# A change to a kernel

A Trainium2 kernel in Tile. Each change is traced through the code before it is run; then its result is given, and at the end why.

## The inputs

From the reference program:

~~~python
D_MODEL = 1024
BATCH = 1
SEQ = 512
DEPTH = 2
GRID_W = 64
CTX_LEN = 256
EPS = 1e-6
RET_HEADS = 4
RET_DK = 64
RET_DV = 128
RET_CHUNK = 128
RET_DECAY_EXP = (5.0, 7.0, 9.0, 11.0)
RET_ROPE_BASE = 10000.0
POOL_GROUPS = 4
POOL_GW = 128
POOL_WINDOWS = (2, 4, 8, 16)
ATT_HEADS = 8
ATT_KV_HEADS = 2
ATT_HD = 64
ATT_WINDOW = 128
ATT_BLOCK = 128
ROPE_BASE = 10000.0
MLP_HIDDEN = 4 * D_MODEL
N_BRANCH = 3
RET_QK_W = RET_HEADS * RET_DK
RET_V_W = RET_HEADS * RET_DV
ATT_Q_W = ATT_HEADS * ATT_HD
ATT_KV_W = ATT_KV_HEADS * ATT_HD
POOL_W = POOL_GROUPS * POOL_GW
CTX_SIDE_SIZES = (RET_QK_W, RET_V_W, ATT_KV_W, ATT_KV_W)
QUERY_SIDE_SIZES = (RET_QK_W, RET_V_W, ATT_Q_W, POOL_W, N_BRANCH * D_MODEL)
IN_SIZES = CTX_SIDE_SIZES + QUERY_SIDE_SIZES
CTX_SIDE_COLS = sum(CTX_SIDE_SIZES)
IN_COLS = sum(IN_SIZES)
kernel_name = 'hybrid_retention_pool_swa_dit_block'
F32 = jnp.float32
_drawn_inputs = setup_inputs
def setup_inputs(seed: int = 0) -> dict:
    key = jax.random.key(seed)
    ks = jax.random.split(key, 21)
    def nrm(k, shape, fan_in):
        return jax.random.normal(k, shape, F32) * fan_in ** -0.5
    def near_one(k, shape):
        return 1.0 + 0.02 * jax.random.normal(k, shape, F32)
    return {
        'x': jax.random.normal(ks[0], (BATCH, SEQ, D_MODEL), F32),
        'c': jax.random.normal(ks[1], (BATCH, D_MODEL), F32),
        'ctx': jax.random.normal(ks[2], (BATCH, CTX_LEN, D_MODEL), F32),
        'c_ctx': jax.random.normal(ks[3], (D_MODEL,), F32),
        'norm1_w': near_one(ks[4], (DEPTH, D_MODEL)),
        'norm2_w': near_one(ks[5], (DEPTH, D_MODEL)),
        'ada_w': nrm(ks[6], (DEPTH, D_MODEL, 6 * D_MODEL), D_MODEL),
        'ada_b': 0.02 * jax.random.normal(ks[7], (DEPTH, 6 * D_MODEL), F32),
        'w_in': nrm(ks[8], (DEPTH, D_MODEL, IN_COLS), D_MODEL),
        'ret_decay': jnp.asarray(RET_DECAY_EXP, F32)[None, None, :]
                     + 0.1 * jax.random.normal(ks[9], (DEPTH, 2, RET_HEADS), F32),
        'pool_w': nrm(ks[10], (DEPTH, POOL_GROUPS, POOL_GW, POOL_GW), POOL_GW),
        'pool_scale': near_one(ks[11], (DEPTH, POOL_W)),
        'q_norm_w': near_one(ks[12], (DEPTH, ATT_HD)),
        'k_norm_w': near_one(ks[13], (DEPTH, ATT_HD)),
        'attn_sink': 0.5 * jax.random.normal(ks[14], (DEPTH, ATT_HEADS), F32),
        'w_ret_out': nrm(ks[15], (DEPTH, RET_V_W, D_MODEL), RET_V_W),
        'w_pool_out': nrm(ks[16], (DEPTH, POOL_W, D_MODEL), POOL_W),
        'w_attn_out': nrm(ks[17], (DEPTH, ATT_Q_W, D_MODEL), ATT_Q_W),
        'w_out': nrm(ks[18], (DEPTH, D_MODEL, D_MODEL), D_MODEL),
        'w_mlp1': nrm(ks[19], (DEPTH, D_MODEL, MLP_HIDDEN), D_MODEL),
        'w_mlp2': nrm(ks[20], (DEPTH, MLP_HIDDEN, D_MODEL), MLP_HIDDEN),
    }
def setup_inputs(seed=0):
    import zlib
    import numpy as np
    out = dict(_drawn_inputs(seed))
    spreads = {}
    factors = {'norm1_w': 3.853,
     'pool_scale': 7.291,
     'q_norm_w': 8.0,
     'k_norm_w': 8.0,
     'attn_sink': 8.0,
     'norm2_w': 8.0}
    for name, (base, spread) in spreads.items():
        noise = np.random.default_rng([zlib.crc32(name.encode()), seed]).standard_normal(out[name].shape)
        drawn = base * np.exp(spread * noise) if base else spread * noise
        out[name] = __import__('jax').numpy.asarray(drawn.astype(out[name].dtype))
    for name, factor in factors.items():
        out[name] = (out[name] * factor).astype(out[name].dtype)
    return out
~~~

## The kernel

This version passes the check below. Parts that the changes do not touch are left out, as marked.

~~~python
import math
from collections import deque
from contextlib import ExitStack
import concourse.bass as bass
import concourse.tile as tile
from concourse import mybir
from concourse._compat import with_exitstack
F32 = mybir.dt.float32
F32R = mybir.dt.float32r
I32 = mybir.dt.int32
AF = mybir.ActivationFunctionType
ALU = mybir.AluOpType
AX = mybir.AxisListType
PSUM = bass.MemoryType.PSUM
P = 128
DM = 1024
KT = DM // P
SEQ = 512
NCTX = 256
TOK = SEQ + NCTX
NLT = SEQ // P
NT = TOK // P
DEPTH = 2
EPS = 1e-6
HID = 4096
# ... lines 26 to 31 stand in the diff
for _n, _w in (("ident", 128), ("mask", 640), ("rcos", 128), ("rsin", 128), ("idx", 4), ("recl", 32), ("recr", 32),
               ("relp", 128), ("reln", 128), ("mge", 128), ("mle", 128), ("acos", 256), ("asin", 256)):
    if _n == "relp":
        NKEEP = _o
    CST[_n] = (_o, _w)
    _o += _w
NCST = _o
@with_exitstack
def kernel_body(
    ctx: ExitStack,
    tc: tile.TileContext,
    x: bass.AP,
    c: bass.AP,
    cx: bass.AP,
    c_ctx: bass.AP,
# ... lines 47 to 62 left out
    w_mlp2: bass.AP,
    cst: bass.AP,
    out: bass.AP,
):
    nc = tc.nc
    V, A, T = nc.vector, nc.scalar, nc.tensor
    const = ctx.enter_context(tc.tile_pool(name="const", bufs=1))
    big = ctx.enter_context(tc.tile_pool(name="big", bufs=11))
    wp = ctx.enter_context(tc.tile_pool(name="wp", bufs=3))
    def bigt(name, dt=F32):
        return big.tile([P, 4, TOK], dt, name=name, tag="big")
    def flat(t):
        return t.rearrange("p a b -> p (a b)")
    class Weights:
        def __init__(self):
            self.plan = []
            self.raw = {}
            self.sp = {}
            self.bg = deque()
# ... lines 82 to 99 stand in the diff
                i = self.ns
# ... lines 101 to 114 stand in the diff
                    half = key[0] == "out" or key[0] in ("m1", "m2") and key[1] == 0
# ... lines 116 to 121 stand in the diff
        def tick(self):
            if self.bg:
# ... lines 124 to 130 stand in the diff
            self.dma(i + 3)
            self.split(i + 2)
            self.i += 1
            k, n = src.shape[1], src.shape[2]
            return tuple(t[:, : k * n].rearrange("p (k n) -> p k n", k=k) for t in self.sp.pop(i))
    W = Weights()
    def wslab(w, r0, nk, c0, n):
        return w[r0 : r0 + nk * P, c0 : c0 + n].rearrange("(k p) n -> p k n", p=P)
    G2 = (4, 6)
    T1 = ((C_RK, C_RV), (C_RV + 256, C_RQ))
    T2 = ((C_RG, C_RG + 256, C_AK, C_AQ, C_AQ + 256, 0, 1, 2, 3), (C_RG, C_RG + 256, C_AK, 3, 2, C_AQ, C_AQ + 256, 1, 0))
    PAIRS = ((0, 1), (2, 3), (4, 5))
    MJ = (2, 3)
    MG = ((((0, 256), (256, 256)), ((512, 256),)), (((0, 256),), ((256, 256),)))
    NG = (((0, 1, 2, 3), (4, 5)), ((0, 1), (2, 3)))
    def bslab(l, b, ft):
        w = (w_ret_out, w_pool_out, w_attn_out)[b][l][:, ft * P : (ft + 1) * P]
        if b < 2:
            return w.rearrange("(k p) n -> p k n", p=P)
        v = w.rearrange("(s g d) n -> s d g n", s=2, d=64)
        return (v[0], v[1])
    def t1_kper(l, pr):
        return 2 if l == 0 and pr == T1[0] else 4
    def tslots(l, key, cb, kh):
        W.add((key, l, cb, kh), wslab(w_in[l], kh * 512, 4, cb, 256))
# ... lines 156 to 161 stand in the diff
            if 0 < ch < 7:
                o.append(("m2", ch - 1, mlp2_groups(l, ch - 1)[0]))
        if l == 0:
            o += [("m2", 6, g) for g in NG[0]]
        else:
            o.append(("m2", 6, mlp2_groups(l, 6)[0]))
        return o
    for l in range(DEPTH):
        for pr in T1:
            kp = t1_kper(l, pr)
            for s in range(KT // kp):
                for cb in pr:
                    W.add(("t", l, cb, s), wslab(w_in[l], s * kp * P, kp, cb, 256))
        for cb in T2[l]:
            if cb < 4:
                W.add(("pu", l, cb), wslab(w_in[l], 0, 8, C_PU + cb * P, P))
            else:
                for kh in range(2):
                    tslots(l, "t", cb, kh)
        for b in range(3):
            for ft in range(G2[l] if b == 2 else 0):
                W.add(("gate", l, b, ft), wslab(w_in[l], 0, 8, C_GT + b * DM + ft * P, P))
            for ft in range(KT):
                if b < 2 or ft >= G2[l]:
                    W.add(("gate", l, b, ft), wslab(w_in[l], 0, 8, C_GT + b * DM + ft * P, P))
                W.add(("br", l, b, ft), bslab(l, b, ft))
        for gr in NG[l]:
            for cb in range(2):
# ... lines 190 to 196 stand in the diff
                for cb in range(2):
                    for kq in range(4 if o[1] == 6 else 2):
                        W.add(("m2", l, o[1], o[2], cb, kq), wslab(w_mlp2[l], o[1] * CHUNK + kq * 256, 2, cb * 512, 512))
    ident = const.tile([P, P], F32, name="ident")
    K = const.tile([P, NKEEP - P], F32, name="K")
    def C(n):
        o, w = CST[n]
        return K[:, o - P : o - P + w]
    sel = const.tile([P, 33], F32, name="sel")
    lgs = const.tile([P, DEPTH, 8], F32, name="lgs")
    cT = const.tile([P, KT, 32], F32, name="cT")
    cols = [const.tile([P, 4, KT, 2], F32, name=f"cols{l}") for l in range(DEPTH)]
    wcol = [const.tile([P, 68], F32, name=f"wcol{l}") for l in range(DEPTH)]
    Dm = const.tile([P, 4, P], F32, name="Dm")
# ... lines 211 to 219 left out
    grow = [tc.dram_tile([2, 2, DM], F32, name=f"grow{l}") for l in range(DEPTH)]
    xs = tc.dram_tile([SEQ, DM], F32, name="xs")
    def rsqrt(dst, v, n, pool):
        t = pool.tile([P, 8 if n <= 8 else 48], F32, name="rsq_t", tag="rsq_t" if n <= 8 else "rsq_T")[:, :n]
        vh = pool.tile([P, 8 if n <= 8 else 48], F32, name="rsq_v", tag="rsq_v" if n <= 8 else "rsq_V")[:, :n]
        V.tensor_scalar(out=dst.bitcast(I32), in0=v.bitcast(I32), scalar1=1, scalar2=None, op0=ALU.logical_shift_right)
        V.tensor_scalar(out=dst.bitcast(I32), in0=dst.bitcast(I32), scalar1=-1.0, scalar2=float(0x5F3759DF), op0=ALU.mult, op1=ALU.add)
        V.tensor_scalar(out=vh, in0=v, scalar1=-0.5, scalar2=None, op0=ALU.mult)
        for _ in range(3):
            V.tensor_tensor(out=t, in0=dst, in1=dst, op=ALU.mult)
            V.tensor_tensor(out=t, in0=t, in1=vh, op=ALU.mult)
            V.scalar_tensor_tensor(out=dst, in0=t, scalar=1.5, in1=dst, op0=ALU.add, op1=ALU.mult)
    def mm3(ps, ah, al, bh, bl, first, last, **kw):
        T.matmul(ps, ah, bh, start=first, stop=False, **kw)
        T.matmul(ps, ah, bl, start=False, stop=False, **kw)
        T.matmul(ps, al, bh, start=False, stop=last, **kw)
    lda = [None]
    E0, E1 = {(3, 0): V, (4, 0): V, (5, 0): V}, A
    def ada_dve(l, v, c0, wk, eng1):
        at = wk.tile([P, DM], F32, name=f"acc{l}{v}{c0}", tag="xn" if l else "jk", bufs=2 if l else 1)
        acc = [at[:, 0:512], at[:, 512:DM]]
        if eng1 is A:
            tm = wk.tile([P, DM], F32, name=f"acm{l}{v}{c0}", tag="xn", bufs=2)
        for s, (rv, ins) in enumerate(ada_load(l, v, c0, 512, nc.gpsimd)):
            lda[0] = getattr(ins, "ins", ins)
            for k in range(4):
                kk = 4 * s + k
                for st, eng in ((0, V), (1, eng1)):
                    w = cT[:, kk, st : st + 1]
                    if eng is A:
                        h = tm[:, 512 * (kk % 2) : 512 * (kk % 2) + 512] if kk else acc[st]
                        A.activation(out=h, in_=rv[:, k, :], func=AF.Copy, scale=w)
                        if kk:
                            nc.gpsimd.tensor_tensor(out=acc[st], in0=acc[st], in1=h, op=ALU.add)
                    elif kk == 0:
                        eng.tensor_scalar(out=acc[st], in0=rv[:, k, :], scalar1=w, scalar2=None, op0=ALU.mult)
                    else:
                        eng.scalar_tensor_tensor(out=acc[st], in0=rv[:, k, :], scalar=w, in1=acc[st], op0=ALU.mult, op1=ALU.add)
            yield None
        return acc
    def ada_load(l, v, c0, n, eng):
        kp = 2048 // n
        for s in range(KT // kp):
            rw = big.tile([P, 6, 512], F32, name=f"adaw{l}{v}{c0}{s}", tag="big")
            rv = rw.rearrange("p a b -> p (a b)")[:, : kp * n].rearrange("p (k n) -> p k n", k=kp)
            yield rv, eng.dma_start(out=rv, in_=wslab(ada_w[l], s * kp * P, kp, v * DM + c0, n))
    def ada(l, v, c0, n, ps_pool, ps_tag, wk, loads=None, eng1=None):
# ... lines 267 to 269 left out
        acc = None
        if eng1 is not None:
            g = ada_dve(l, v, c0, wk, eng1)
            while acc is None:
                try:
                    next(g)
                    yield 1.0
                except StopIteration as e:
                    acc = e.value
        pa = ps_pool.tile([P, 512], F32, name=f"ada{l}{v}{c0}", tag=ps_tag)
        for st in range(2 if acc else 0):
            for g in range(G):
                T.matmul(pa[32 * g : 32 * g + 32, :P], sel[:, 1 - st : 33 - st], acc[st][:, P * g : P * g + P],
                         start=(st == 0), stop=(st == 1 and not gate), skip_group_check=True, tile_position=(0, 32 * g))
        for s, (rv, ins) in enumerate(() if acc else loads or ada_load(l, v, c0, n, nc.gpsimd)):
            lda[0] = getattr(ins, "ins", ins)
            for k in range(kp):
                for g in range(G):
                    T.matmul(pa[32 * g : 32 * g + 32, :P], cT[:, kp * s + k, :], rv[:, k, P * g : P * g + P],
                             start=(s + k == 0), stop=(kp * s + k == KT - 1 and not gate), skip_group_check=True, tile_position=(0, 32 * g))
            yield 1.0
        row = wk.tile([P, P], F32, name=f"adar{l}{v}{c0}", tag="rt", bufs=2)
        if gate:
            for g in range(G):
                o = 16 + 8 * v + c0 // P + g
                T.matmul(pa[32 * g : 32 * g + 32, :P], wcol[l][:, o : o + 1].to_broadcast([P, 32]), ident, start=False, stop=True,
                         skip_group_check=True, tile_position=(0, 32 * g))
# ... lines 297 to 300 left out
        else:
            V.tensor_copy(row[: 32 * G], pa[: 32 * G, :P])
            vi = {0: 0, 1: 1, 3: 2, 4: 3}[v]
            ks = slice(c0 // P, c0 // P + G)
            pt = ps_pool.tile([P, 512], F32, name=f"adat{l}{v}{c0}", tag=ps_tag)
            T.transpose(pt[:, : 32 * G], row[: 32 * G], ident[: 32 * G, : 32 * G])
            dst = cols[l][:, vi, ks, :]
            src = pt[:, : 32 * G].rearrange("p (g q) -> p g q", g=G)[:, :, 0:2]
            bias = wcol[l][:, 16 + 8 * v : 24 + 8 * v][:, ks]
            V.tensor_tensor(out=dst, in0=src, in1=bias.unsqueeze(2).to_broadcast([P, G, 2]), op=ALU.add)
            if v in (1, 4):
                nw = (wcol[l][:, 0:8] if v == 1 else wcol[l][:, 8:16])[:, ks]
                V.scalar_tensor_tensor(out=dst, in0=dst, scalar=1.0, in1=nw.unsqueeze(2).to_broadcast([P, G, 2]), op0=ALU.add, op1=ALU.mult)
        yield 0.5
    def load_rows(l, wk, eng):
        rows = wk.tile([68, P], F32, name=f"lrows{l}", tag="rt", bufs=2)
        for src, r in ((norm1_w, 0), (norm2_w, 8), (ada_b, 16), (pool_scale, 64)):
            n = src.shape[1] // P
            eng.dma_start(out=rows[r : r + n, :], in_=src[l].rearrange("(k p) -> k p", p=P))
# ... lines 320 to 324 left out
    def log_gammas(wk):
        n = DEPTH * 8
        dec, z, u, um, eq = (wk.tile([P, n], F32, name=nm, tag=nm) for nm in ("dec", "z", "u", "um", "eq"))
        lg = lgs.rearrange("p l h -> p (l h)")
        nc.sync.dma_start(out=dec, in_=ret_decay.rearrange("l a b -> (l a b)").partition_broadcast(P))
        A.activation(out=z, in_=dec, func=AF.Exp, scale=-math.log(2.0))
        V.tensor_scalar(out=u, in0=z, scalar1=-1.0, scalar2=1.0, op0=ALU.mult, op1=ALU.add)
        A.activation(out=lg, in_=u, func=AF.Ln)
        V.tensor_scalar(out=um, in0=u, scalar1=1.0, scalar2=-1.0, op0=ALU.subtract, op1=ALU.mult)
        V.tensor_scalar(out=eq, in0=um, scalar1=0.0, scalar2=None, op0=ALU.is_equal)
        V.tensor_tensor(out=um, in0=um, in1=eq, op=ALU.add)
        V.reciprocal(out=um, in_=um)
        V.tensor_tensor(out=um, in0=um, in1=z, op=ALU.mult)
        V.tensor_tensor(out=lg, in0=lg, in1=um, op=ALU.mult)
        V.scalar_tensor_tensor(out=eq, in0=eq, scalar=-1.0, in1=z, op0=ALU.mult, op1=ALU.mult)
        V.tensor_tensor(out=lg, in0=lg, in1=eq, op=ALU.add)
    def mixer_consts(l, wk):
        K2 = wk.tile([P, NCST - NKEEP], F32, name=f"K2{l}", tag="K2", bufs=1)
# ... lines 343 to 349 left out
        V.tensor_scalar(out=nsink, in0=sinkb, scalar1=-1.0, scalar2=None, op0=ALU.mult)
        lg = lgs[:, l, :]
        for h in range(4):
            for d in range(2):
                col = lg[:, 4 * d + h : 4 * d + h + 1]
                A.activation(out=zeta[:, h, d : d + 1], in_=C("idx")[:, d : d + 1], func=AF.Exp, scale=col)
                A.activation(out=xi[:, h, d : d + 1], in_=C("idx")[:, 2 + d : 3 + d], func=AF.Exp, scale=col)
                et = wk.tile([P, P], F32, name=f"et{l}{h}{d}", tag="et")
                A.activation(out=et, in_=C("reln" if d else "relp"), func=AF.Exp, scale=col)
# ... lines 359 to 363 left out
        V.tensor_scalar(out=zeta, in0=zeta, scalar1=0.125, scalar2=None, op0=ALU.mult)
        for d in range(2):
            r = slice(64 * d, 64 * d + 64)
            A.activation(out=gC[r, :], in_=lg[r, 4 * d : 4 * d + 4], func=AF.Exp, scale=128.0)
# ... lines 368 to 371 left out
    def t_multi(specs, xh, xl, nk, kper, n, psp, tag):
        per = 512 // n
        banks = {}
        for s in range(nk // kper):
            for ci, (key, tiles, evict) in enumerate(specs):
                wh, wl = W.next(key + (s,))
                for ti, t in enumerate(tiles):
                    if s == 0 and ti % per == 0:
                        banks[ci, ti // per] = psp.tile([P, 512], F32, name=f"tg{t}", tag=tag)
                    bk = banks[ci, ti // per]
                    ps = bk[:, (ti % per) * n : (ti % per + 1) * n]
# ... lines 383 to 393 left out
    class Banks:
        def __init__(self, es, nm, **tags):
            self.p = {k: es.enter_context(tc.tile_pool(name=f"{nm}_{k}", bufs=b, space=PSUM, reuse_waits="tile")) for k, b in tags.items()}
        def tile(self, shape, dt, name, tag, bufs=None):
            return self.p[tag].tile(shape, dt, name=name, tag=tag)
# ... lines 399 to 421 left out
    def layer(l, u_in):
        last = l == DEPTH - 1
        tiles = list(range(NLT)) if last else list(range(NT))
# ... lines 425 to 428 left out
        ps = Banks(es, f"psn{l}", g=6, r=2)
        wk = es.enter_context(tc.tile_pool(name=f"wk_n{l}", bufs=1, reuse_waits="tile"))
# ... lines 431 to 436 left out
        if l == 0:
# ... lines 438 to 441 left out
            xr_in = [big.tile([P, 3, DM], F32, name=f"x0{q}", tag="big") for q in range(2)]
            xv = [xr_in[t // 3][:, t % 3, :] for t in range(NT)]
# ... lines 444 to 506 left out
        def rope_ret(dst):
            cosb = C("rcos").rearrange("p (t d) -> p t d", t=4)
            sinb = C("rsin").rearrange("p (t d) -> p t d", t=4)
            for t in range(0, 4, 2):
                ta = wk.tile([P, 2, 8, 32], F32, name=f"ra{t}", tag="sq")
                tb = wk.tile([P, 2, 8, 32], F32, name=f"rb{t}", tag="Pt")
                src = dst[:, t : t + 2, :].rearrange("p t (g d) -> p t g d", d=32)
                cb = cosb[:, t : t + 2, :].unsqueeze(2).to_broadcast([P, 2, 8, 32])
# ... lines 515 to 532 left out
        ps = Banks(es, f"psr{l}", g=3, r=5)
        esv = ExitStack()
        wkv = esv.enter_context(tc.tile_pool(name=f"wk_v{l}", bufs=1, reuse_waits="tile"))
        wk = es.enter_context(tc.tile_pool(name=f"wk_r{l}", bufs=1, reuse_waits="tile"))
# ... lines 537 to 544 left out
        def pool_gen(*gs):
            for g in gs:
                wh, wl = W.next(("pu", l, g))
# ... lines 548 to 569 left out
                for s in range(g + 1):
                    st = 1 if s == 0 else 1 << (s - 1)
                    dst = wk.tile([P, 800], F32, name=f"ps{g}{s}", tag=f"pls{s % 2}")
# ... lines 573 to 595 left out
        def ret_gen():
# ... lines 597 to 607 left out
            for i, t in enumerate(CHF):
# ... lines 609 to 614 left out
                if i < 5:
# ... lines 616 to 618 left out
                    else:
                        for h in range(4):
                            hs = slice(h * P, (h + 1) * P)
# ... lines 622 to 627 left out
            for t, pv in ((4, 3), (3, 2), (2, 1), (1, 0)):
                for h in range(4):
                    hs = slice(h * P, (h + 1) * P)
# ... lines 631 to 634 left out
            order = tiles if last else [4, 5, 0, 1, 2, 3]
            st = {}
# ... lines 637 to 664 left out
            def s_y(t):
# ... lines 666 to 670 left out
                sq = wk.tile([P, 4, P], F32, name=f"sq{t}", tag="sq")
# ... lines 672 to 678 left out
                th = wk.tile([P, 512], F32, name=f"thr{t}", tag="sq")
                A.activation(out=th, in_=rg[:, t, :], func=AF.Tanh, scale=0.5)
                V.scalar_tensor_tensor(out=th, in0=th, scalar=1.0, in1=rg[:, t, :], op0=ALU.add, op1=ALU.mult)
                for h in range(4):
                    hs = slice(h * P, (h + 1) * P)
# ... lines 684 to 700 left out
        def head_sums(src, nh, ss, tg):
            n = len(src.shape)
            sq = wk.tile([P, 512], F32, name="sqn", tag=tg, bufs=1)[:, : nh * 64].rearrange("p (h d) -> p h d", d=64)
# ... lines 704 to 711 left out
        def head_rope(src, rs, s, t, tg, eng=V):
# ... lines 713 to 768 left out
        hl = {}
# ... lines 770 to 813 left out
        ps = Banks(es, f"psa{l}", g=3, s=1, m1=2, m2=1)
        wkt = es.enter_context(tc.tile_pool(name=f"wk_t{l}", bufs=2, reuse_waits="tile"))
        wk = es.enter_context(tc.tile_pool(name=f"wk_a{l}", bufs=2, reuse_waits="tile"))
# ... lines 817 to 822 left out
        def to_hilo_att(nm):
            bh, bl = bigt(f"{nm}h{l}", F32R), bigt(f"{nm}l{l}", F32R)
            for t in tiles:
                sl = slice(t * P, (t + 1) * P)
                src = aq[:, t, :].rearrange("p (g i) -> p g i", g=4)
                A.activation(out=bh[:, :, sl], in_=src, func=AF.Copy)
                V.tensor_tensor(out=bl[:, :, sl], in0=src, in1=bh[:, :, sl].bitcast(F32), op=ALU.subtract)
            return bh, bl
        y = [bigt(f"y{l}{q}") for q in range(2)]
        def gate(b, ft, ths):
            gh, gl = W.next(("gate", l, b, ft))
            for (t0, n), th in zip(groups, ths):
                pg = ps.tile([P, 512], F32, name=f"pg{ft}{t0}", tag="g")
                for k in range(KT):
                    mm3(pg[:, :n], gh[:, k, :], gl[:, k, :], xh(k)[:, t0 : t0 + n], xl(k)[:, t0 : t0 + n], k == 0, k == KT - 1)
                    if k % 4 == 3:
                        W.tick()
                        yield 4 * 3 * n / 2400.0
                A.activation(out=th, in_=pg[:, :n], func=AF.Tanh, scale=0.5)
        th2 = []
        def gate2_gen():
            th2.append(flat(bigt(f"th2{l}"))[:, : G2[l] * ntok].rearrange("p (a n) -> p a n", n=ntok))
            for ft in range(G2[l]):
                yield from gate(2, ft, [th2[0][:, ft, t0 : t0 + n] for t0, n in groups])
        def branch_gen(b, mk):
            bh = bl = None
            for ft in range(KT):
                if b == 2 and ft < G2[l]:
                    ths = [th2[0][:, ft, t0 : t0 + n] for t0, n in groups]
                else:
                    ths = [wkt.tile([P, 512], F32, name=f"th{ft}{t0}", tag="th")[:, :n] for t0, n in groups]
                    yield from gate(b, ft, ths)
                if bh is None:
                    bh, bl = mk()
                if b == 2 and ft % 4 == 0:
                    yh[ft // 4] = bigt(f"yh{l}{ft // 4}", F32R)
                    yl[ft // 4] = bigt(f"yl{l}{ft // 4}", F32R)
                ph, pl = W.next(("br", l, b, ft))
                for (t0, n), th in zip(groups, ths):
                    pb = ps.tile([P, 512], F32, name=f"pb{ft}{t0}", tag="g")
                    for k in range(4):
                        mm3(pb[:, :n], ph[:, k, :], pl[:, k, :], bh[:, k, t0 : t0 + n], bl[:, k, t0 : t0 + n], k == 0, k == 3)
                    ysl = y[ft // 4][:, ft % 4, t0 : t0 + n]
                    if b == 0:
                        V.scalar_tensor_tensor(out=ysl, in0=th, scalar=1.0, in1=pb[:, :n], op0=ALU.add, op1=ALU.mult)
                    else:
                        V.scalar_tensor_tensor(out=th, in0=th, scalar=1.0, in1=pb[:, :n], op0=ALU.add, op1=ALU.mult)
                        V.tensor_tensor(out=ysl, in0=ysl, in1=th, op=ALU.add)
                    if b == 2:
                        hs = yh[ft // 4][:, ft % 4, t0 : t0 + n]
                        ls = yl[ft // 4][:, ft % 4, t0 : t0 + n]
                        A.activation(out=hs, in_=ysl, func=AF.Copy, scale=0.5)
                        V.scalar_tensor_tensor(out=ls, in0=ysl, scalar=0.5, in1=hs.bitcast(F32), op0=ALU.mult, op1=ALU.subtract)
                    W.tick()
                    yield 4 * 3 * n / 2400.0
        def att_gen():
            units = []
            for n in qtiles:
                if n >= NLT:
                    blks = [4, 5]
                else:
                    blks = ([n - 1] if n > 0 else []) + [n, 4, 5] + ([n + 1] if n < NLT - 1 else [])
                for p in range(4):
                    units.append((n, p, blks))
            st = {}
            qn = {}
            def prep_q(n, e):
                pt = ps.tile([P, 2, P], F32, name=f"pq{n}{e}", tag="m1")
                for p in range(2):
                    T.transpose(pt[:, p, :], aq[:, n, (2 * e + p) * P : (2 * e + p + 1) * P], ident)
                QS = [wk.tile([P, 2, P], F32R, name=f"QS{n}{e}{v}", tag=f"QS{e}{v}", bufs=1) for v in range(2)]
                for v in range(2):
                    r, o = KV[v], KV[1 - v]
                    A.activation(out=QS[v][r], in_=pt[r], func=AF.Copy)
                    V.tensor_tensor(out=QS[v][o], in0=pt[r], in1=QS[v][r].bitcast(F32), op=ALU.subtract)
                qn[n, e] = QS
            def sA(u):
# ... lines 900 to 903 left out
                nm = wk.tile([P, 2], F32, name=f"nm{n}{p}", tag="nm")
                sm = wk.tile([P, 2], F32, name=f"sm{n}{p}", tag="sm")
                Es = []
                for v in range(2):
                    S = ps.tile([P, 1024], F32, name=f"S{n}{p}{v}", tag="s")
                    runs = []
                    for i, b in enumerate(blks):
                        if runs and blks[i - 1] == b - 1 and b != 4 and (runs[-1][0] * P) // 512 == (i * P) // 512:
                            runs[-1][2] += 1
                        else:
                            runs.append([i, b, 1])
                    for bank in range(2):
                        rs_ = [r for r in runs if (r[0] * P) // 512 == bank]
                        mms = [(r, h) for h in range(2) for r in rs_]
                        for q, ((i, b, m), h) in enumerate(mms):
                            ks = slice(b * P, (b + m) * P)
                            kx = (KL if h else KH)[v][:, ks]
                            T.matmul(S[:, i * P : (i + m) * P], QS[v][:, p % 2, :], kx, start=(q == 0), stop=(h == 1), skip_group_check=True)
                    E = wk.tile([P, 640], F32, name=f"E{n}{p}{v}", tag="E", bufs=4)
                    if n >= NLT:
                        V.tensor_reduce(out=mx[:, v : v + 1], in_=S[:, :256], axis=AX.X, op=ALU.max)
                        Es.append((E, S[:, :256]))
                    else:
# ... lines 927 to 929 left out
                        Es.append((E, E[:, : nb * P]))
                    V.tensor_scalar(out=nm[:, v : v + 1], in0=mx[:, v : v + 1], scalar1=-SC, scalar2=nsink[:, 4 * v + p : 4 * v + p + 1],
                                    op0=ALU.mult, op1=ALU.min)
                    A.activation(out=E[:, : nb * P], in_=Es[v][1], func=AF.Exp, scale=SC, bias=nm[:, v : v + 1], accum_out=sm[:, v : v + 1])
                sk = sinkb.rearrange("p (v g) -> p g v", v=2)[:, p, :]
                V.tensor_tensor(out=mx, in0=nm, in1=sk, op=ALU.add)
                A.activation(out=mx, in_=mx, func=AF.Exp)
# ... lines 937 to 941 left out
                st[u[:2]] = [e for e, _ in Es]
            def sB(u):
                n, p, blks = u
                Es = st.pop(u[:2])
                nb = len(blks)
                nf = min(nb, 4)
                m2 = ps.tile([P, 4, P], F32, name=f"m2{n}{p}", tag="m2")
                PT = wk.tile([P, 2, 5, P], F32, name=f"PT{n}{p}", tag="PT", bufs=1)
                for v in range(2):
                    m1 = ps.tile([P, 4, P], F32, name=f"m1{n}{p}{v}", tag="m1")
                    for i in range(nf):
                        T.transpose(m1[:, i, :], Es[v][:, i * P : (i + 1) * P], ident)
                    A.activation(out=PT[:, v, :nf, :], in_=m1[:, :nf, :], func=AF.Copy)
                    if nb > 4:
                        T.transpose(m2[:, v, :], Es[v][:, 4 * P :], ident)
                if nb > 4:
                    V.tensor_copy(PT[:, :, 4, :], m2[:, :2, :])
                for i, b in enumerate(blks):
                    for v in range(2):
                        T.matmul(m2[KV[v], 2, :], vt[:, b, 64 * v : 64 * v + 64], PT[:, v, i, :], start=(i == 0), stop=(i == nb - 1),
                                 tile_position=(0, 64 * v), skip_group_check=True)
                V.tensor_copy(aq[:, n, p * P : (p + 1) * P], m2[:, 2, :])
            for e in range(2):
                prep_q(units[0][0], e)
            yield 3.0
            need = 8.0 if not last else 7.5
            for i in range(len(units) + 1):
# ... lines 969 to 974 left out
                yield need
        f3 = Filler(chainup(branch_gen(0, lambda: hl["r"]), branch_gen(1, lambda: to_hilo_feat(pm, "bp")), gate2_gen()))
# ... lines 977 to 979 left out
        f4 = Filler(branch_gen(2, lambda: to_hilo_att("ba")))
        f4.drain()
        es.close()
        esv.close()
        es = ExitStack()
        ps = Banks(es, f"pso{l}", g=6, t=2)
        wk = es.enter_context(tc.tile_pool(name=f"wk_m{l}", bufs=2, reuse_waits="tile"))
        xr = [big.tile([P, 3, DM], F32, name=f"xr{l}{q}", tag="big") for q in range(2)]
        for t in tiles:
            if l == 0:
                s = x[t * P : (t + 1) * P, :] if t < NLT else cx[(t - NLT) * P : (t - NLT + 1) * P, :]
            else:
                s = xs[t * P : (t + 1) * P, :]
            nc.gpsimd.dma_start(out=xr[t // 3][:, t % 3, :], in_=s)
        def load_g(i):
            gs = []
            for s in range(1 if last else 2):
                gt = wk.tile([P, DM], F32, name=f"g{i}{s}", tag=f"gb{s}", bufs=1)
                nc.gpsimd.dma_start(out=gt, in_=grow[l][i, s].partition_broadcast(P))
                gs.append(gt)
            return gs
        g1 = load_g(0)
        def resid(gs, cb):
            def ev(bk, ts):
                t = ts[0]
                g = gs[0 if t < NLT else 1][:, cb * 512 : cb * 512 + 512]
                tmp = wk.tile([P, 512], F32, name=f"rt{t}", tag="rt")
                xv = xr[t // 3][:, t % 3, cb * 512 : cb * 512 + 512]
                V.tensor_tensor(out=tmp, in0=bk, in1=g, op=ALU.mult)
                V.tensor_tensor(out=xv, in0=xv, in1=tmp, op=ALU.add)
            return ev
        yhk = lambda k: yh[k // 4][:, k % 4, :]
        ylk = lambda k: yl[k // 4][:, k % 4, :]
        u2h = [bigt(f"u2h{l}{q}", F32R) for q in range(2)]
        u2l = [bigt(f"u2l{l}{q}", F32R) for q in range(2)]
# ... lines 1015 to 1023 stand in the diff
                for k in range(KT):
                    mm3(ph[:, :n], wh[:, k, :], wl[:, k, :], u2hk(k)[:, t0 : t0 + n], u2lk(k)[:, t0 : t0 + n], k == 0, k == KT - 1)
                    if k % 4 == 3:
# ... lines 1027 to 1032 stand in the diff
                A.activation(out=hh[:, j, t0 : t0 + n], in_=a[:, :n], func=AF.Copy)
                V.tensor_tensor(out=hl_[:, j, t0 : t0 + n], in0=a[:, :n], in1=hh[:, j, t0 : t0 + n].bitcast(F32), op=ALU.subtract)
            js = range(4)
            if ch == 0:
                ws = {}
                for i, gs in enumerate(MG[l]):
                    for j in range(MJ[l]):
                        if i == 0:
                            ws[j] = W.next(("m1", l, 0, j))
                        for t0, n in gs:
                            yield from part(j, ws[j], t0, n, i > 0)
                    yield None
                js = range(MJ[l], 4)
            for j in js:
                w = W.next(("m1", l, ch, j))
                for t0, n in groups:
                    yield from part(j, w, t0, n)
        def mlp_gen():
# ... lines 1051 to 1056 stand in the diff
                    for cb in range(2):
                        yield from t_gemm(("m2", l, ch, gr, cb), lambda k: hs[ch + k // 4][0][:, k % 4, :],
                                          lambda k: hs[ch + k // 4][1][:, k % 4, :], nk, 2, 512, gr, ps, "g", resid(g2, cb))
                        if last and ch == 6:
                            store_x(512 * cb, 512)
                    if not last and ch == 6:
                        yield None
        fm = Filler(mlp_gen())
        def store_x(c0=0, n=DM):
            for t in range(NLT):
                nc.sync.dma_start(out=(out if last else xs)[t * P : (t + 1) * P, c0 : c0 + n], in_=xr[t // 3][:, t % 3, c0 : c0 + n])
        def early():
            for u in fm.gen:
                if u is None:
                    return
        for q, gr in enumerate(NG[l]):
            for cb in range(2):
                for _ in t_gemm(("out", l, gr, cb), yhk, ylk, KT, 2, 512, gr, ps, "g", resid(g1, cb)):
# ... lines 1075 to 1077 left out
            norm_group(gr, [xr[t // 3][:, t % 3, :] for t in gr], cl[:, 3], cl[:, 2], u2h, u2l, wk, ps, "t")
        early()
        g2 = load_g(1)
        if not last:
            layer_consts(l + 1, ps, "t", load_rows(l + 1, wk, nc.gpsimd))
            for _ in chainup(*[ada(l + 1, v, c0, 512, ps, "t", wk, None, E1) for v in range(6) for c0 in (0, 512)]):
                fm.adv(8.0)
        un_ = None
        if not last:
            nh = [bigt(f"uh{l + 1}{q}", F32R) for q in range(2)]
            nl = [bigt(f"ul{l + 1}{q}", F32R) for q in range(2)]
            un_ = (nh, nl)
        for gr in NG[0] if not last else ():
# ... lines 1091 to 1093 left out
            norm_group(gr, [xr[t // 3][:, t % 3, :] for t in gr], cols[l + 1][:, 1], cols[l + 1][:, 0], nh, nl, wk, ps, "t")
# ... lines 1095 to 1097 left out
    def norm_stats(ts, xts, outs, wk):
# ... lines 1099 to 1101 left out
        for i in range(n):
            junk = outs[i] if outs is not xts else wk.tile([P, DM], F32, name=f"jk{ts[i]}", tag="jk", bufs=1)
            A.activation(out=junk, in_=xts[i], func=AF.Square, accum_out=ss[:, i : i + 1])
        V.tensor_scalar(out=ss[:, :n], in0=ss[:, :n], scalar1=1.0 / DM, scalar2=EPS, op0=ALU.mult, op1=ALU.add)
# ... lines 1106 to 1108 left out
    def norm_mod(ts, xns, q, a, sh, uh, ul, wk, psp, tag):
        s = 0 if ts[0] < NLT else 1
        n = len(ts) * P
        pt = psp.tile([P, 2, 256], F32, name=f"xt{ts[0]}{q}", tag=tag)
        u = wk.tile([P, 2, 256], F32, name=f"un{ts[0]}{q}", tag="un", bufs=3)
# ... lines 1114 to 1116 left out
        for e in range(2):
            kk = 2 * q + e
            if e:
                A.activation(out=u[:, e, :n], in_=pt[:, e, :n], func=AF.Identity, scale=a[:, kk, s : s + 1], bias=sh[:, kk, s : s + 1])
# ... lines 1121 to 1123 left out
        sl = slice(ts[0] * P, ts[0] * P + n)
        ks = slice(2 * (q % 2), 2 * (q % 2) + 2)
        hv = uh[q // 2][:, ks, sl]
        A.activation(out=hv, in_=u[:, :, :n], func=AF.Copy)
        V.tensor_tensor(out=ul[q // 2][:, ks, sl], in0=u[:, :, :n], in1=hv.bitcast(F32), op=ALU.subtract)
    def norm_group(ts, xts, a, sh, uh, ul, wk, psp, tag):
        xns = [wk.tile([P, DM], F32, name=f"xn{t}", tag="xn", bufs=2) for t in ts[:2]]
        if len(ts) > 2:
            xb = big.tile([P, 3, DM], F32, name=f"xnb{ts[0]}", tag="big")
# ... lines 1133 to 1141 left out
def _constants():
# ... lines 1143 to 1157 left out
    def angles(pos, base, half):
        fr = np.power(f(base), -np.arange(half, dtype=f) / f(half)).astype(f)
# ... lines 1160 to 1168 left out
    put("asin", np.sin(an))
    put("idx", np.stack([P - 1 - p, p, p + 1, P - p], 1))
    rl, rr = np.zeros((4, 8), f), np.zeros((4, 8), f)
    for g, w in enumerate(WINDOWS):
        h = w // 2
        rl[g, :h] = f(1) / (np.arange(h) + h).astype(f)
        rr[g, : h - 1] = f(1) / (w - 1 - np.arange(h - 1)).astype(f)
    put("recl", np.broadcast_to(rl.reshape(1, 32), (P, 32)))
    put("recr", np.broadcast_to(rr.reshape(1, 32), (P, 32)))
    return k
_INS = ['x', 'c', 'ctx', 'c_ctx', 'norm1_w', 'norm2_w', 'ada_w', 'ada_b', 'w_in', 'ret_decay', 'pool_w', 'pool_scale',
        'q_norm_w', 'k_norm_w', 'attn_sink', 'w_ret_out', 'w_pool_out', 'w_attn_out', 'w_out', 'w_mlp1', 'w_mlp2']
def kernel(**inputs):
    import numpy as _np
    import concourse.bacc as _bacc
# ... lines 1184 to 1190 stand in the diff
        if name in ("x", "c", "ctx"):
            a = a.reshape(a.shape[1:] if name != "c" else (-1,))
        arrays[f"in_{name}_dram"] = a
        args.append(nc.dram_tensor(f"in_{name}_dram", a.shape, _mybir.dt.from_np(a.dtype), kind="ExternalInput").ap())
    args.append(nc.dram_tensor("out_0_dram", (SEQ, DM), _mybir.dt.float32, kind="ExternalOutput").ap())
    with _tile.TileContext(nc, schedule_with_timeline_sim=True) as tc:
        kernel_body(tc, *args)
    r = _run(nc, [arrays], core_ids=[0])
    return r.results[0]["out_0_dram"].reshape(1, SEQ, DM)
~~~

## The check

Each version is built for the chip and then run in the instruction-level simulator with its race detector on. The run must end, and the outputs must be finite and agree with the reference within bounds. A version can fail by a data race, a semaphore race, a deadlock, NaN or inf, wrong values, a read of memory that it has not written, or a refusal by the build. The simulator fills memory that was never written with NaN and refuses most reads of bytes that still belong to an earlier tile. Tile gives a tile its slot at its first write; tiles of one tag take their slots in the order in which the code first writes them, while other ready work may be reordered; a deadlock over slots is found when the kernel is built.

## Change 1, to the kernel above

~~~diff
--- before.py
+++ after.py
@@ -26,6 +26,8 @@
 CHUNK = 512
 NEG = -1.0e30
 WINDOWS = (2, 4, 8, 16)
+STR = (1,)
+NSC = 6
 C_RK, C_RV, C_AK, C_RQ, C_RG, C_AQ, C_PU, C_GT = 0, 256, 768, 1024, 1280, 1792, 2304, 2816
 CST = {}
 _o = 0
@@ -82,18 +84,25 @@
             self.i = 0
             self.nd = 0
             self.ns = 0
-        def add(self, key, src):
-            self.plan.append((key, src if isinstance(src, tuple) else (src,)))
+            self.nr = 0
+        def add(self, key, src, pre=None, name=None):
+            self.plan.append((key, src if isinstance(src, tuple) else (src,), pre, name or len(self.plan)))
+        def load(self, name, src):
+            k, n = src[0].shape[1], src[0].shape[2]
+            r = wp.tile([P, 1024], F32, name=f"wr{self.nr}", tag="raw", bufs=6)
+            self.nr += 1
+            m = P // len(src)
+            for q, sq in enumerate(src):
+                nc.sync.dma_start(out=r[q * m : (q + 1) * m, : k * n].rearrange("p (k n) -> p k n", k=k), in_=sq)
+            self.raw[name] = r
         def dma(self, upto):
             while self.nd <= min(upto, len(self.plan) - 1):
-                i = self.nd
-                src = self.plan[i][1]
-                k, n = src[0].shape[1], src[0].shape[2]
-                r = wp.tile([P, 1024], F32, name=f"wr{i}", tag="raw")
-                m = P // len(src)
-                for q, sq in enumerate(src):
-                    nc.sync.dma_start(out=r[q * m : (q + 1) * m, : k * n].rearrange("p (k n) -> p k n", k=k), in_=sq)
-                self.raw[i] = r
+                key, src, pre, name = self.plan[self.nd]
+                if pre is None:
+                    self.load(name, src)
+                else:
+                    for nm, ap in pre[0]:
+                        self.load(nm, (ap,))
                 self.nd += 1
         def split(self, upto):
             while self.ns <= min(upto, len(self.plan) - 1):
@@ -101,14 +110,16 @@
                 src = self.plan[i][1][0]
                 m = src.shape[1] * src.shape[2]
                 box = {}
-                key = self.plan[i][0]
-                eng = V if key[0] in ("m1", "m2") and not (key[0] == "m1" and key[1:3] == (1, 0) and key[3] > 1) or key[:2] == ("t", 0) and key[2] < C_AK else nc.gpsimd
-                def piece(i=i, a=0, b=512, box=box, eng=eng):
+                key, _, pre, name = self.plan[i]
+                if pre is not None and pre[1]:
+                    self.bg.append((i, lambda pre=pre: self.combine(pre[1])))
+                eng = V if key[0] == "s2" or key[0] in ("m1", "m2") and not (key[0] == "m1" and key[1:3] == (1, 0) and key[3] > 1) or key[:2] == ("t", 0) and key[2] < C_AK else nc.gpsimd
+                def piece(i=i, a=0, b=512, box=box, eng=eng, name=name):
                     if not box:
                         box["h"] = wp.tile([P, 1024], F32R, name=f"wh{i}", tag="wh")
                         box["l"] = wp.tile([P, 1024], F32R, name=f"wl{i}", tag="wl")
                         self.sp[i] = (box["h"], box["l"])
-                    r = self.raw[i]
+                    r = self.raw[name]
                     A.activation(out=box["h"][:, a:b], in_=r[:, a:b], func=AF.Copy)
                     eng.tensor_tensor(out=box["l"][:, a:b], in0=r[:, a:b], in1=box["h"][:, a:b].bitcast(F32), op=ALU.subtract)
                 for a in range(0, m, 512):
@@ -116,6 +127,12 @@
                     e = {"eng": nc.gpsimd if a else V} if half else {}
                     self.bg.append((i, lambda a=a, piece=piece, e=e: piece(a=a, b=a + 512, **e)))
                 self.ns += 1
+        def combine(self, op):
+            o, a, b, f = op
+            t = wp.tile([P, 1024], F32, name=f"wr{self.nr}", tag="raw", bufs=6)
+            self.nr += 1
+            nc.gpsimd.tensor_tensor(out=t, in0=self.raw[a], in1=self.raw[b], op=f)
+            self.raw[o] = t
         def start(self):
             self.dma(2)
             self.split(1)
@@ -124,7 +141,7 @@
                 self.bg.popleft()[1]()
         def next(self, key):
             i = self.i
-            want, (src, *_) = self.plan[i]
+            want, (src, *_) = self.plan[i][:2]
             assert want == key, (want, key)
             while self.bg and self.bg[0][0] <= i:
                 self.tick()
@@ -156,6 +173,12 @@
     def mlp2_groups(l, ch):
         return NG[0] if l == 0 and ch >= 6 else (tuple(range(NT if l == 0 else NLT)),)
     def mlp_order(l):
+        if l in STR:
+            o = [("m1", 0)]
+            for ch in range(1, NSC):
+                o += [("m1", ch), ("s2", ch - 1)]
+            o += [("s2", NSC - 1), ("fold",), ("m1", 6), ("m1", 7)]
+            return o + [("m2", 6, g) for g in (NG[0] if l == 0 else mlp2_groups(l, 6))]
         o = []
         for ch in range(8):
             o.append(("m1", ch))
@@ -190,7 +213,18 @@
                 for kq in range(4):
                     W.add(("out", l, gr, cb, kq), wslab(w_out[l], kq * 256, 2, cb * 512, 512))
         for o in mlp_order(l):
-            if o[0] == "m1":
+            if o[0] == "fold":
+                continue
+            if o[0] == "s2":
+                q = [[wslab(w_mlp2[l], o[1] * CHUNK + kh * 256, 2, c * 512, 512) for c in range(2)] for kh in range(2)]
+                nm = lambda x: (l, o[1], x)
+                sub, b11, b12, b21, b22, t1, t2, t3, t4 = ALU.subtract, *(nm(x) for x in ("11", "12", "21", "22", "t1", "t2", "t3", "t4"))
+                for pq, loads, op, of in ((1, [(b11, q[0][0])], None, b11), (5, [(b12, q[0][1])], (t1, b12, b11, sub), t1),
+                                          (6, [(b22, q[1][1])], (t2, b22, t1, sub), t2), (3, [], None, b22),
+                                          (7, [], (t3, b22, b12, sub), t3), (2, [(b21, q[1][0])], None, b21),
+                                          (4, [], (t4, b21, t2, sub), t4)):
+                    W.add(("s2", l, o[1], pq), q[0][0], (loads, op), of)
+            elif o[0] == "m1":
                 for j in range(4):
                     W.add(("m1", l, o[1], j), wslab(w_mlp1[l], 0, 8, o[1] * CHUNK + j * P, P))
             else:
@@ -1015,9 +1049,84 @@
         u2hk = lambda k: u2h[k // 4][:, k % 4, :]
         u2lk = lambda k: u2l[k // 4][:, k % 4, :]
         hs = {}
+        strass = l in STR
+        nu = len(tiles) // 2
+        HT = nu * P
+        acc = {}
+        def strassen(ch):
+            hb = hs.pop(ch)
+            per = 3 * DM // (4 * HT)
+            ob = [big.tile([P, 3 * DM], F32R, name=f"ob{l}{ch}{q}", tag="big") for q in range(1 if last else 2)]
+            ns = per * len(ob)
+            oh, ol = [], []
+            for q in range(ns):
+                o = ob[q // per][:, (q % per) * 4 * HT : (q % per + 1) * 4 * HT]
+                oh.append(o[:, : 2 * HT].rearrange("p (k n) -> p k n", k=2))
+                ol.append(o[:, 2 * HT :].rearrange("p (k n) -> p k n", k=2))
+            tmp = wk.tile([P, 2, HT], F32, name=f"stt{l}{ch}", tag="stt", bufs=1)
+            blk = lambda th, kh: hb[:, 2 * kh : 2 * kh + 2, th * HT : th * HT + HT]
+            add, sub = ALU.add, ALU.subtract
+            pre = {5: (tmp, blk(1, 0), blk(1, 1), add), 6: (tmp, tmp, blk(0, 0), sub), 3: (tmp, blk(0, 1), tmp, sub),
+                   7: (blk(1, 0), blk(0, 0), blk(1, 0), sub)}
+            raw = {1: blk(0, 0), 2: blk(0, 1), 4: blk(1, 1)}
+            order = (1, 5, 6, 3, 7, 2, 4)
+            def prep(q):
+                pq, s = order[q], q % ns
+                if pq in pre:
+                    d, a, b, f = pre[pq]
+                    V.tensor_tensor(out=d, in0=a, in1=b, op=f)
+                    src = d
+                else:
+                    src = raw[pq]
+                A.activation(out=oh[s], in_=src, func=AF.Copy)
+                V.tensor_tensor(out=ol[s], in0=src, in1=oh[s].bitcast(F32), op=sub)
+            dst = {1: (0, 0), 5: (1, 1), 6: (0, 1), 3: (0, 1), 7: (1, 1), 2: (0, 0), 4: (1, 0)}
+            chain = {1: "x", 6: "x", 7: "x", 4: "x", 5: "y", 3: "y", 2: "z"}
+            banks = {}
+            if not acc:
+                ab = [big.tile([P, 3, DM], F32, name=f"acc{l}{q}", tag="big") for q in range(1 if last else 2)]
+                acc[0] = [xr[1][:, 1 + t, :] if last and t < 2 else ab[(t - 2) // 3 if last else t // 3][:, (t - 2) % 3 if last else t % 3, :] for t in tiles]
+            seen = acc.setdefault("seen", set())
+            prep(0)
+            prep(1)
+            for q, pq in enumerate(order):
+                if q + 2 < 7:
+                    prep(q + 2)
+                wh, wl = W.next(("s2", l, ch, pq))
+                s = q % ns
+                for i in range(nu):
+                    key = chain[pq], i
+                    new = key not in banks
+                    if new:
+                        banks[key] = ps.tile([P, 512], F32, name=f"st{l}{ch}{pq}{i}", tag="g")
+                    bk = banks[key]
+                    c = slice(i * P, i * P + P)
+                    for k in range(2):
+                        mm3(bk, oh[s][:, k, c], ol[s][:, k, c], wh[:, k, :], wl[:, k, :], new and k == 0, k == 1, skip_group_check=True)
+                    th, cb = dst[pq]
+                    t = th * nu + i
+                    av = acc[0][t][:, cb * 512 : cb * 512 + 512]
+                    if (t, cb) in seen:
+                        V.tensor_tensor(out=av, in0=bk, in1=av, op=ALU.add)
+                    else:
+                        seen.add((t, cb))
+                        A.activation(out=av, in_=bk, func=AF.Copy)
+                    W.tick()
+                    yield 6 * 512 / 2400.0
+        def fold():
+            for t in tiles:
+                av = acc[0][t]
+                xv = xr[t // 3][:, t % 3, :]
+                V.tensor_tensor(out=av, in0=av, in1=g2[0 if t < NLT else 1], op=ALU.mult)
+                V.tensor_tensor(out=xv, in0=xv, in1=av, op=ALU.add)
+                yield 0.0
         def mlp1(ch):
-            hh, hl_ = bigt(f"hh{l}{ch}", F32R), bigt(f"hl{l}{ch}", F32R)
-            hs[ch] = (hh, hl_)
+            base = strass and ch < NSC
+            if base:
+                hb = hs[ch] = bigt(f"hb{l}{ch}")
+            else:
+                hh, hl_ = bigt(f"hh{l}{ch}", F32R), bigt(f"hl{l}{ch}", F32R)
+                hs[ch] = (hh, hl_)
             def part(j, w, t0, n, tick=True):
                 wh, wl = w
                 ph = ps.tile([P, 512], F32, name=f"ph{j}{t0}", tag="g")
@@ -1027,6 +1136,11 @@
                         if tick:
                             W.tick()
                         yield 4 * 3 * n / 2400.0
+                if base:
+                    a = hb[:, j, t0 : t0 + n]
+                    A.activation(out=a, in_=ph[:, :n], func=AF.Relu)
+                    A.activation(out=a, in_=a, func=AF.Square)
+                    return
                 a = wk.tile([P, 512], F32, name=f"ha{j}{t0}", tag="un", bufs=3)
                 A.activation(out=a[:, :n], in_=ph[:, :n], func=AF.Relu)
                 V.tensor_tensor(out=a[:, :n], in0=a[:, :n], in1=a[:, :n], op=ALU.mult)
@@ -1051,6 +1165,10 @@
             for o in mlp_order(l):
                 if o[0] == "m1":
                     yield from mlp1(o[1])
+                elif o[0] == "s2":
+                    yield from strassen(o[1])
+                elif o[0] == "fold":
+                    yield from fold()
                 else:
                     _, ch, gr = o
                     nk = 8 if ch == 6 else 4
@@ -1184,7 +1302,7 @@
     import concourse.tile as _tile
     from concourse import mybir as _mybir
     from concourse.bass_utils import run_bass_kernel_spmd as _run
-    nc = _bacc.Bacc("TRN2", target_bir_lowering=False, num_devices=1)
+    nc = _bacc.Bacc("TRN2", target_bir_lowering=False, num_devices=1, dynamic_dma_scratch_size=4096)
     arrays, args = {}, []
     for name in _INS + ["consts"]:
         a = _constants() if name == "consts" else _np.ascontiguousarray(inputs[name])
~~~

### Trace

1. The hunks in order.
- Constants `STR = (1,)`, `NSC = 6`.
- `Weights.add/load/dma`: plan entries gain `pre` and `name`; tag `raw` goes from 3 to 6 slots.
- `split`: queues `combine`, reads `self.raw[name]`, uses V for `s2`.
- `combine`: a GpSimd subtract into a new `raw` tile.
- `next`: unpacks `[:2]`.
- `mlp_order(1)`: m1 0, m1 1, s2 0, …, m1 5, s2 4, s2 5, fold, m1 6, m1 7, m2 6.
- Plan: seven `s2` entries per chunk.
- `strassen`, `fold`: tags `big` (`ob`, `ab`), `stt`, PSUM `g`, and `xr[1][:, 1:3]`.
- `mlp1`: one fp32 `hb` for chunks 0 to 5, with Relu and Square on ScalarE.
- `mlp_gen`: dispatch of the new kinds.
- `dynamic_dma_scratch_size=4096`.

2. Plan against use. `strassen` calls `W.next` in `order = (1, 5, 6, 3, 7, 2, 4)`, the plan's order. The unpacking has nine targets and 1 + 8 values. Ordinary entries get the plan index as `name`, and `load` and `piece` both use it. Chunks 6 and 7 still fill `hs[6]`, `hs[7]` as hi/lo pairs for `m2` with `nk = 8`.

3. Do the seven products give the four blocks? `blk(th, kh)` is A with token half `th` and hidden half `kh`. `q[kh][c]` holds the matching 256 rows of `w_mlp2`, in the same `(k p)` layout.
- Left side: S1 = A21+A22 (5), S2 = S1−A11 (6), S4 = A12−S2 (3), S3 = A11−A21 (7).
- Right side: t1 = B12−B11, t2 = B22−t1, t3 = B22−B12, t4 = B21−t2.
- Chain x holds P1, then P1+P6, then +P7, then +A22·t4. Chain y holds P5, then P5+P3. Chain z holds P2.
- (0,0) gets P1+P2 = A11B11+A12B21.
- (0,1) gets (P1+P6)+(P5+P3). With S2 = S1−A11 and t2 = B22−t1 this reduces to A11B12+A12B22.
- (1,1) gets P5+(P1+P6+P7), and (1,0) gets P1+P6+P7+A22(B21−t2). These are Winograd's C22 and C21, with the sign folded into t4.
The algebra holds.

4. Operand ring. For l = 1: `nu = 2`, `HT = 256`, `per = 3072 // 1024 = 3`, `ns = 3`. Slot s spans elements 1024s to 1024s+1023 of 3072. At q = 0, `prep(2)` writes slot 2. At q = 1, `prep(3)` writes slot 0, whose readers (q = 0) are already traced. At q = 4, `prep(6)` writes slot 0, last read at q = 3. No slot is overwritten before its matmuls are traced, so Tile sees ordinary write-after-read edges. The in-place product 7 overwrites A21, whose only other reader is `prep(1)`, traced earlier; products 2 and 4 read A12 and A22.

5. PSUM. Tag `g` has 6 banks, and one chunk takes x0, x1, y0, y1, z0, z1, exactly 6, each a whole 2 KiB bank. Could another `g` tile be held meanwhile? The `fm.adv` interleave is under `if not last`, and each `ph` is freed by its Relu, which reads no data from `strassen`. For s2 5 after s2 4, the y banks are free after product 3.
`start` is `new and k == 0`, so each bank is cleared once. The Trainium skill, "PSUM — Partial Sum Buffer", states that the last-matmul flag has no effect and that a synchronised read in mid-group is allowed. It warns that two engines on one bank collide; here the ScalarE or V read and the following matmul touch the same tile, so Tile orders them. Each V add has a single PSUM input.

6. Accumulators: is anything read unwritten? Tiles 0 and 1 use `xr[1][:, 1]` and `xr[1][:, 2]`, which layer 1 leaves unused, since tile 3 is `xr[1][:, 0]`. Tiles 2 and 3 use `ab[0][:, 0]` and `ab[0][:, 1]`. In chunk 0 the `seen` test makes the first write a Copy: product 1 for (0,0),(1,0); product 5 for (2,1),(3,1); product 6 for (0,1),(1,1); product 4 for (2,0),(3,0). All eight halves are written before an add or `fold` reads them. `g2` is bound before `fold`, because `early()` stops at the unchanged `yield None` points of `mlp1(0)`. The call sites in lines 1075 to 1077 are left out.

7. Can `raw` deadlock at 6 slots? Let e be the index of product 1. `next(i)` forces the queue up to i, loads i+3 and queues i+2; `strassen` ticks twice per product. Taking the most delayed queue:
- `next(e-3)` to `next(e-1)` load b11, b12, b22.
- After `next(e)` a tick writes t1; after `next(e+1)`, t2.
- `next(e+2)` loads b21, `next(e+3)` loads m0, then a tick writes t3.
- `next(e+4)` loads m1, `next(e+5)` loads m2, then a tick writes t4.
At t3 the held tiles are b12, b22, t2, b21, m0 and t3: 6. b11 and t1 have only earlier readers. m1 and m2 take the slots of b12 and b22, freed by t3 and the split of b22. At t4 the held tiles are t2, b21, m0, m1, m2 and t4: 6 again. The slot comes from t3, whose split is traced earlier and waits only on a `wh`/`wl` slot freed by earlier matmuls. For s2 4 followed by s2 5, the next b11, b12, b22 replace m0 to m2 and the count stays 6. With slots drawn from the free pool the peak equals `bufs=6`, with no margin and no cycle. Each combine is queued ahead of its pieces and after its inputs' loads.

8. Tag `big`, 11 slots. During `strassen`: `xr` 2, `u2h`/`u2l` 4, two `hb`, `ob`, `ab`, which is 10, leaving one for the next tile. After `fold`: 6 plus 4 for chunks 6 and 7, again 10. In the early phase `hb` takes one slot where `hh`, `hl` took two.

9. SBUF. `wp` grows by 3 × 4096 = 12288 bytes per partition. The Trainium skill, "SBUF — State Buffer", gives the descriptor scratch as 16 KiB; 16384 − 4096 = 12288 bytes are returned, so the net is zero. `stt` adds 2048 bytes to `wk_m1` only, which lacks the 4096-byte `gb1` of `wk_m0`. The full total cannot be formed, as tiles are left out. The largest printed GpSimd load, `ada_load`, has 128 × 4 runs of 2 KiB. How many descriptors a 4096-byte scratch holds, the Trainium skill does not say.

10. Operands. `combine` uses SBUF fp32 only, which GpSimd may touch. Relu reads PSUM on ScalarE and Square works in place in SBUF; the read-after-write is a tracked tile dependency. `prep` writes float32r from ScalarE and V into SBUF with both V inputs starting at partition 0. The added cancellation acts on fp32 values, split hi/lo after the subtraction, so the error should grow by a small factor only. The bound itself is not printed.

11. Weighing. No fault follows from the printed lines. The open risks, in order: the reduced scratch, which the build could refuse; the zero-margin counts of `raw` and `g`; the rounding growth. The riskiest new access is `combine` writing t3 while b12 and b22 are held, closed by `bufs=6`. The version is expected to pass.

Verdict before the run: it passes the check (chance of passing: 70 in 100).

### Result

The version passed the check. It also gave the right result on a Trainium2 chip.

## Why change 1 passed

A near version deadlocked:

~~~text
DeadlockException: Deadlock detected!
Tile ob111_18293 (needed by I-18296, InstTensorTensor from kernel.py::1076) is waiting for a slot of tag 'big' of pool 'big' (bufs=11); all of that tag's slots are held by acc10_17975, acc11_17976, hb11_17832, hb12_18151, ob110_18292, u2h10_17120, u2h11_17121, u2l10_17122, u2l11_17123, xr10_17112, xr11_17113.
Tile wh271_18396 (needed by I-18398, InstActivation from kernel.py::123) is waiting for a slot of tag 'wh' of pool 'wp' (bufs=3); all of that tag's slots are held by wh268_18320, wh269_18347, wh270_18365.
[cut]
~~~

From that version to this one (the hunks that bear on the fault; 4 others are left out):

~~~diff
--- before.py
+++ after.py
@@ -1056,24 +1056,25 @@
         def strassen(ch):
             hb = hs.pop(ch)
-            ob = [big.tile([P, 3 * DM], F32R, name=f"ob{l}{ch}{q}", tag="big") for q in range(2)]
-            oh, ol, tmp = [], [], []
-            for q in range(3):
-                o = ob[q // 2][:, (q % 2) * 1536 : (q % 2) * 1536 + 1536]
+            per = 3 * DM // (4 * HT)
+            ob = [big.tile([P, 3 * DM], F32R, name=f"ob{l}{ch}{q}", tag="big") for q in range(1 if last else 2)]
+            ns = per * len(ob)
+            oh, ol = [], []
+            for q in range(ns):
+                o = ob[q // per][:, (q % per) * 4 * HT : (q % per + 1) * 4 * HT]
                 oh.append(o[:, : 2 * HT].rearrange("p (k n) -> p k n", k=2))
-                ol.append(o[:, 2 * HT : 4 * HT].rearrange("p (k n) -> p k n", k=2))
-            for q in range(2):
-                o = ob[1][:, 1536 + q * 768 : 1536 + q * 768 + 2 * HT].bitcast(F32)
-                tmp.append(o.rearrange("p (k n) -> p k n", k=2))
+                ol.append(o[:, 2 * HT :].rearrange("p (k n) -> p k n", k=2))
+            tmp = wk.tile([P, 2, HT], F32, name=f"stt{l}{ch}", tag="stt", bufs=1)
             blk = lambda th, kh: hb[:, 2 * kh : 2 * kh + 2, th * HT : th * HT + HT]
             add, sub = ALU.add, ALU.subtract
-            pre = {5: (0, blk(1, 0), blk(1, 1), add), 6: (1, tmp[0], blk(0, 0), sub), 3: (0, blk(0, 1), tmp[1], sub), 7: (1, blk(0, 0), blk(1, 0), sub)}
+            pre = {5: (tmp, blk(1, 0), blk(1, 1), add), 6: (tmp, tmp, blk(0, 0), sub), 3: (tmp, blk(0, 1), tmp, sub),
+                   7: (blk(1, 0), blk(0, 0), blk(1, 0), sub)}
             raw = {1: blk(0, 0), 2: blk(0, 1), 4: blk(1, 1)}
             order = (1, 5, 6, 3, 7, 2, 4)
             def prep(q):
-                pq, s = order[q], q % 3
+                pq, s = order[q], q % ns
                 if pq in pre:
                     d, a, b, f = pre[pq]
-                    V.tensor_tensor(out=tmp[d], in0=a, in1=b, op=f)
-                    src = tmp[d]
+                    V.tensor_tensor(out=d, in0=a, in1=b, op=f)
+                    src = d
                 else:
                     src = raw[pq]
@@ -1084,5 +1085,6 @@
             banks = {}
             if not acc:
-                acc[0] = [big.tile([P, 3, DM], F32, name=f"acc{l}{q}", tag="big") for q in range(2)]
+                ab = [big.tile([P, 3, DM], F32, name=f"acc{l}{q}", tag="big") for q in range(1 if last else 2)]
+                acc[0] = [xr[1][:, 1 + t, :] if last and t < 2 else ab[(t - 2) // 3 if last else t // 3][:, (t - 2) % 3 if last else t % 3, :] for t in tiles]
             seen = acc.setdefault("seen", set())
             prep(0)
~~~

The deciding place is tag `big`, `bufs=11`, during `strassen` in layer 1. The rule comes from the message: a tile waits when all slots of its tag are held, and the holders never free them if they depend on the waiting tile. Here the holders are `xr` 2, `u2h`/`u2l` 4, two `hb`, one `ob`, one `ab`: 10.

Two lines keep that count. `ob` is built over `range(1 if last else 2)`: with `HT = 256`, three hi/lo slots of `4 * HT` fill one tile of 3072 elements, and the scratch moves to tag `stt` and, for product 7, in place into `blk(1, 0)`. The accumulators put tiles 0 and 1 in `xr[1][:, 1 + t, :]`, rows that layer 1 leaves unused, so one `ab` suffices.

The near version used `range(2)` for both, which needs 12. Its message lists 11 holders, with `acc10`, `acc11`, `hb11`, `hb12` and `ob110` among them, while `ob111` waits. `u2` and `xr` have later readers, `acc` lasts until `fold`, `hb11` and `ob110` are read by the blocked `strassen`, and `hb12` by the next one. The wait of `wh271` likely follows, since the matmuls that free `wh` lack operands. The build found the cycle, so no program came out. Undoing only one line gives 11 (not run).

The trace in hindsight. The forecast was right. Step 8 decided it: its count of 10 for `big` matches the near version's holders less the second `acc`; that version needed 12. Step 7 is off by one entry. Entry e+6 (product 4) has an empty load list, so `next(e+3)` loads nothing, and m0, m1, m2 come at `next(e+4)` to `next(e+6)`. With the step's own timing, t3 is written with b12, b22, t2 and b21 held, and t4 with t2, b21, m0 and m1 held: 5 each time, not 6. Step 11's "zero-margin counts" is therefore false for `raw`, and also for `g`: the y banks are free after product 3, before product 2 takes the z banks, so a chunk needs only 4 banks at once. Step 11, however, left `big` out of its ranked risks, and step 8 did not quote the two `range(1 if last else 2)` lines. Step 6 rested on left-out lines for the `early()` calls, step 7 on an assumed queue timing, step 9 on an unformed total and an unknown descriptor capacity. The result settles, for these inputs, that 6 `raw` slots and 6 `g` banks build, that the 4096-byte scratch is accepted and ran on the chip, and that the rounding stays within bounds.

To carry over. When a change adds tiles to a shared tag with fixed `bufs`, list every tile of that tag that is held at the new tile's first write, including long-lived accumulators and a producer running one chunk ahead, and compare the count with `bufs`.
